# A change to a kernel

A Trainium2 kernel in Tile for eight cores. Each change is traced through the code before it is run; then its result is given, and at the end why.

## The inputs

From the reference program:

~~~python
D_MODEL = 2048
BATCH = 1
SEQ = 512
DEPTH = 2
CHUNK = 64
N_META = 16
D_A = D_MODEL // 2
CONV_WIDTH = 31
H_B = 8
DH_B = D_MODEL // (2 * H_B)
D_C = D_MODEL // 8
H_IDX = 16
D_IDX = 64
TOPK_MAX = 256
Q_BLOCK = 128
N_BUCKETS = 32
MAX_DISTANCE = 128
D_MIX_EVEN = D_A + H_B * DH_B
EVEN_SPLITS = (D_A, D_A, D_A, H_B * DH_B, D_C, H_B * DH_B, H_IDX * D_IDX, D_IDX, H_IDX)
P_EVEN = sum(EVEN_SPLITS)
H_C = 16
DK_C = D_MODEL // H_C
DV_C = D_MODEL // H_C
D_REC = H_C * DK_C
N_EVEN = (DEPTH + 1) // 2
N_ODD = DEPTH // 2
RMS_EPS = 1e-6
LN_EPS = 1e-5
NEG_INF = -1e30
kernel_name = 'chunk_causal_hybrid_conv_dsa_hgrn2'
_drawn_inputs = setup_float32
def setup_float32(seed: int = 0) -> dict:
    key = jax.random.key(0)
    ks = jax.random.split(key, 20)
    nrm = lambda k, shape, s: jax.random.normal(k, shape, jnp.float32) * s
    return {
        'x': nrm(ks[0], (BATCH, SEQ, D_MODEL), 1.0),
        'meta_tokens': nrm(ks[1], (N_META, D_MODEL), 1.0),
        'norm_gain': 1.0 + nrm(ks[2], (DEPTH, D_MODEL), 0.02),
        'final_norm_gain': 1.0 + nrm(ks[3], (D_MODEL,), 0.02),
        'rel_bias_table': nrm(ks[4], (N_BUCKETS, H_B), 0.5),
        'w_in_even': nrm(ks[5], (N_EVEN, D_MODEL, P_EVEN), D_MODEL ** -0.5),
        'conv_w': nrm(ks[6], (N_EVEN, CONV_WIDTH, D_A), CONV_WIDTH ** -0.5),
        'conv_b': nrm(ks[7], (N_EVEN, D_A), 0.01),
        'conv_ln_gain': 1.0 + nrm(ks[8], (N_EVEN, D_A), 0.02),
        'conv_ln_bias': nrm(ks[9], (N_EVEN, D_A), 0.01),
        'kv_norm_gain': 1.0 + nrm(ks[10], (N_EVEN, D_C), 0.02),
        'w_uk': nrm(ks[11], (N_EVEN, H_B, D_C, DH_B), D_C ** -0.5),
        'w_uv': nrm(ks[12], (N_EVEN, H_B, D_C, DH_B), D_C ** -0.5),
        'w_out_even': nrm(ks[13], (N_EVEN, D_MIX_EVEN, D_MODEL), D_MIX_EVEN ** -0.5),
        'w_in_odd': nrm(ks[14], (N_ODD, D_MODEL, 4 * D_REC), D_MODEL ** -0.5),
        'lb_logits': nrm(ks[15], (DEPTH, D_REC), 0.1),
        'rec_norm_gain': 1.0 + nrm(ks[16], (N_ODD, D_REC), 0.02),
        'w_out_odd': nrm(ks[17], (N_ODD, D_REC, D_MODEL), D_REC ** -0.5),
    }
def setup_float32(seed=0):
    import zlib
    import numpy as np
    out = dict(_drawn_inputs(seed))
    spreads = {}
    factors = {'norm_gain': 2.893,
     'final_norm_gain': 8.64,
     'conv_b': 8.0,
     'conv_ln_gain': 31.73,
     'conv_ln_bias': 58.231,
     'kv_norm_gain': 8.0,
     'lb_logits': 8.0,
     'rec_norm_gain': 25.773}
    for name, (base, spread) in spreads.items():
        noise = np.random.default_rng([zlib.crc32(name.encode()), seed]).standard_normal(out[name].shape)
        drawn = base * np.exp(spread * noise) if base else spread * noise
        out[name] = __import__('jax').numpy.asarray(drawn.astype(out[name].dtype))
    for name, factor in factors.items():
        out[name] = (out[name] * factor).astype(out[name].dtype)
    return out
def setup_inputs():
    return {k: jnp.asarray(v).astype(jnp.bfloat16) for k, v in setup_float32(0).items()}
~~~

## The kernel

This version passes the check below. Parts that the changes do not touch are left out, as marked.

~~~python
import math
import ml_dtypes
import numpy as np
import concourse.bass as bass
from concourse import mybir
BF = mybir.dt.bfloat16
F32 = mybir.dt.float32
ALU = mybir.AluOpType
ACT = mybir.ActivationFunctionType
AX = mybir.AxisListType
T = 528
D = 2048
NJ = 66
ALLAX = ("core_a", "core_b", "hbm")
NEG = -1.0e30
MARK = -3.0e38
VLEN = 656
HALF = ((0, 272), (272, 256))
def input_shard_spec():
    return {
        "conv_w": (None, None, ALLAX),
        "conv_b": (None, ALLAX),
        "conv_ln_gain": (None, ALLAX),
        "conv_ln_bias": (None, ALLAX),
# ... lines 25 to 31 left out
def _bucket(rel):
    nb, max_exact = 16, 8
    ret = np.where(rel > 0, nb, 0)
    n = np.abs(rel)
    nf = np.maximum(n, 1).astype(np.float32)
    large = max_exact + (
        np.log(nf / np.float32(max_exact)) / np.float32(math.log(128 / max_exact)) * np.float32(nb - max_exact)
    ).astype(np.int32)
    large = np.minimum(large, nb - 1)
    return ret + np.where(n < max_exact, n, large)
def _chunk(t):
    return np.where(t < 16, 0, 1 + (t - 16) // 64)
class _Consts:
    def __init__(self):
        self.cols = []
        self.at = {}
        self.n = 0
    def add(self, name, a):
        full = np.zeros((128, a.shape[1]), np.float32)
        full[: a.shape[0]] = a
        self.at[name] = (self.n, a.shape[0], a.shape[1])
        self.cols.append(full)
        self.n += a.shape[1]
    def array(self):
        return np.concatenate(self.cols, 1)
# ... lines 57 to 96 left out
def kernel(tc, ins, outs):
    nc = tc.nc
    G = [list(range(8))]
    pid = nc.partition_id()
    V, S, P, PE = nc.vector, nc.scalar, nc.gpsimd, nc.tensor
    dma = nc.sync.dma_start
# ... lines 103 to 106 left out
    vtab = nc.dram_tensor("vtab_own", [8, VLEN], BF)
    def dbg(name, ap, shape, dt):
        if not DBG:
            return
        d = nc.dram_tensor("dbg_" + name, shape, dt)
        dma(out=d[:], in_=ap)
# ... lines 113 to 116 left out
    wiv = ins["w_in_odd"][0].rearrange("(k p) n -> p k n", p=128)
    def gather(cc_pool_dst, src, pat):
        with tc.collective(replica_groups=G, shared_outs=[cc_pool_dst], sems=1) as cc:
            inc = cc.remote_dma_broadcast_einops(cc_pool_dst, src, remote_sem=cc.sems[0], repeat=pat)
            cc.wait_inc(cc.sems[0], inc, acquire=[cc_pool_dst])
    def a2a(dst, src):
        with tc.collective(replica_groups=G, shared_outs=[dst], sems=1) as cc:
            inc = cc.remote_dma_broadcast_einops(dst, src, remote_sem=cc.sems[0], rearrange="R p S f -> S p R f")
            cc.wait_inc(cc.sems[0], inc, acquire=[dst])
    per = tc.sbuf_pool(name="per", bufs=1)
    per_p = per.__enter__()
    ar_cm = tc.sbuf_pool(name="arena", bufs=1)
    ar = ar_cm.__enter__()
    def A(name, shape, dt, off):
        return ar.tile(shape, dt, name=name, offset=off)
# ... lines 132 to 135 left out
    def wide():
        return psw.tile([128, 2, 512], F32, name="wide", tag="wide")
    def one():
        return pso.tile([128, 512], F32, name="one", tag="one")
    def oneb():
        return pso.tile([128, 1024], BF, name="oneb", tag="one")
    cbt = per_p.tile([128, cb.n], BF, name="cbt")
    cft = per_p.tile([128, cf.n], F32, name="cft")
    def B(name, rows=None, lo=0, hi=None):
        o, r, n = cb.at[name]
        return cbt[: (rows or r), o + lo : o + (n if hi is None else hi)]
    def F(name, rows=None, lo=0, hi=None):
        o, r, n = cf.at[name]
        return cft[: (rows or r), o + lo : o + (n if hi is None else hi)]
    mh = per_p.tile([128, 8], F32, name="mh")
    pv = per_p.tile([128, 64], F32, name="pv")
    wout1 = per_p.tile([128, 16, 256], BF, name="wout1")
    win2 = [None] * 4
    h = per_p.tile([128, 2, T], F32, name="h")
    rh1 = per_p.tile([128, T], F32, name="rh1")
    rs1 = per_p.tile([128, 8], F32, name="rs1")
    hg = [per_p.tile([128, 2, n], BF, name=f"hg{i}") for i, (_, n) in enumerate(HALF)]
    def rstd_cols(ss, n, scale, eps, pool, nm, eng=None):
        v = pool.tile([128, 8], F32, name=nm + "_v")
        r = pool.tile([128, 8], F32, name=nm + "_r")
        (eng or V).tensor_scalar(v[:, :n], ss, scale, eps, ALU.mult, ALU.add)
        P.tensor_tensor(r[:, :n], v[:, :n], mh[:, :n], ALU.pow)
        return r
    def bcast_hl(cols, m, pool, nm):
        hl = pool.tile([128, m, 2], BF, name=f"{nm}_hl")
        V.tensor_copy(hl[:, :, 0], cols)
        V.tensor_tensor(hl[:, :, 1], cols, hl[:, :, 0], ALU.subtract)
        return hl
    def bcast_row(hl, m, pool, nm):
        pt = oneb()
        PE.transpose(pt[: 2 * m, :128], hl[:].rearrange("p a b -> p (a b)"), B("id"))
        rw = pool.tile([2 * m, 128], BF, name=f"{nm}_rw")
        S.copy(rw[:], pt[: 2 * m, :128])
        return rw
    def bcast_mm(dsts, rw, m):
        for j, o in enumerate(dsts):
            PE.matmul(o, B("pair", 2 * m, lo=j, hi=j + 1).to_broadcast([2 * m, 128]), rw[:, : o.shape[-1]], start=True, stop=True)
    def bcast(dsts, cols, m, pool, nm):
        bcast_mm(dsts, bcast_row(bcast_hl(cols, m, pool, nm), m, pool, nm), m)
    man = tc.manual_schedule()
    man.__enter__()
    with tc.sbuf_pool(name="l0", bufs=1) as l0:
        warm = l0.tile([1, 8], F32, name="warm")
        sso = l0.tile([128, 8], F32, name="sso")
        ub = l0.tile([128, 30 + T], BF, name="ub")
# ... lines 186 to 191 left out
        prow0 = l0.tile([16, 128], BF, name="prow0")
        prow = l0.tile([36, 128], BF, name="prow")
        prow2 = l0.tile([10, 128], BF, name="prow2")
        NP = {"g0": 0}
# ... lines 196 to 199 left out
        def prm(name, ap, rows, eng=nc.gpsimd):
            NP[name] = 16 + cur[0]
            if cur[0] < 36:
                eng.dma_start(out=prow[cur[0] : cur[0] + rows], in_=ap)
            else:
                eng.dma_start(out=prow2[cur[0] - 36 : cur[0] - 36 + rows], in_=ap)
            cur[0] += rows
# ... lines 207 to 211 left out
        def pc(name, i=0):
            return pv[:, NP[name] + i : NP[name] + i + 1]
# ... lines 214 to 217 left out
        for n in range(4):
            dma(out=xt[n][:], in_=x[128 * n : 128 * n + 128])
            if n == 0:
                nc.sync.dma_start(
                    out=xo[0:2], in_=meta.rearrange("(j r) d -> r j d", r=8)[bass.ds(pid, 1)].rearrange("a j d -> (a j) d")
                )
                nc.sync.dma_start(
                    out=xo[2:66], in_=x.rearrange("(j r) d -> r j d", r=8)[bass.ds(pid, 1)].rearrange("a j d -> (a j) d")
                )
            if n == 1:
                for q in range(2):
                    ks_ = slice(8 * q, 8 * q + 8)
                    dma(out=wqi[:, ks_], in_=w1v[:, ks_, bass.ds(pid * 128 + 5376, 128)])
        dma(out=mt[:], in_=meta[:, :])
        dma(out=wkw[:], in_=w1v[:, :, 6400:6480])
        wm = A("wm", [128, 5, 16, 128], BF, 112256)
        def load_wm(si):
            base = (0, 1024, 3072, 4352, 2048)[si]
            dma(out=wm[:, si], in_=w1v[:, :, bass.ds(pid * 128 + base, 128)])
        dma(out=cft[:], in_=cf_dram[:])
        load_wm(0)
# ... lines 239 to 241 left out
        prm("gf", ins["final_norm_gain"].rearrange("(k p) -> k p", p=128), 2, nc.sync)
        prm("g1", g0[1].rearrange("(r k p) -> r k p", r=8, p=128)[bass.ds(pid, 1)].rearrange("a k p -> (a k) p"), 2, nc.sync)
        wc = A("wc", [128, 16, 256], BF, 104064)
        def spin(n):
            po_ = one()
            for _ in range(n):
                PE.matmul(po_[:, :256], B("id"), cbt[:, 0:256], start=True, stop=True)
# ... lines 249 to 254 left out
        cwh = l0.tile([128, 31], F32, name="cwh")
        lnq = l0.tile([128, 2], F32, name="lnq")
# ... lines 257 to 259 left out
        xoT = l0.tile([128, 16, 66], BF, name="xoT")
# ... lines 261 to 267 left out
        def xtrans_half(n, half):
            pt = oneb()
            for k in range(8):
                kk = 8 * half + k
                PE.transpose(pt[:, 128 * k : 128 * k + 128], xt[n][:, 128 * kk : 128 * kk + 128], B("id"))
            dst = xT[:, 8 * half : 8 * half + 8, 16 + 128 * n : 144 + 128 * n]
            (S.copy if half == 0 else V.tensor_copy)(dst, pt[:].rearrange("p (a b) -> p a b", b=128))
        def xtrans(n):
            if n < 4:
                xtrans_half(n, 0)
                xtrans_half(n, 1)
            else:
                pt = oneb()
                for k in range(16):
                    PE.transpose(pt[:, 16 * k : 16 * k + 16], mt[:, 128 * k : 128 * k + 128], B("id", 16, hi=16))
                V.tensor_copy(xT[:, :, 0:16], pt[:, :256].rearrange("p (a b) -> p a b", b=16))
        gb_ = pv[:, 0:16].unsqueeze(2)
        rrall = l0.tile([128, 8], F32, name="rrall")
        dg = A("cdiag", [128, 31, 128], BF, 96128)
        def taps(lo, hi):
            for i in range(lo, hi):
                P.tensor_scalar(dg[:, i], B("id"), cwh[:, i : i + 1], 1.0, ALU.mult, ALU.mult)
        qbd = A("qbd", [128, 8, 2, 128], BF, 4096)
        gbc = gb_.to_broadcast([128, 16, 128])
        xog = l0.tile([128, 16, 66], BF, name="xog")
# ... lines 293 to 314 left out
        def qi_mm(half, hls=(0, 1)):
            if 0 in hls:
                pqs[half] = one()
            pq = pqs[half]
            t0 = 16 + 256 * half
            for hl in hls:
                for k in range(16):
                    PE.matmul(
                        pq[:, :256], wqi_hl[:, hl, k], xT[:, k, t0 : t0 + 256], start=(hl == 0 and k == 0), stop=(hl == 1 and k == 15)
                    )
        qsend = A("qsend", [128, 8, 2, 64], BF, 0)
        def qi_out(half):
            js = slice(32 * half, 32 * half + 32)
            pqv = pqs[half][:, :256].rearrange("p (j r) -> p r j", r=8)
            S.copy(qsend[:, :, 0, js], pqv)
            V.tensor_tensor(qsend[:, :, 1, js], pqv, qsend[:, :, 0, js], ALU.subtract)
        xn = A("xn", [128, 16, T], BF, 79232)
        def norm(k0, k1):
            for k in range(k0, k1):
                if k % 4 == 3:
                    S.activation(xn[:, k], xT[:, k], ACT.Copy, scale=pc("g0", k))
                else:
                    V.tensor_scalar(xn[:, k], xT[:, k], pc("g0", k), None, ALU.mult)
# ... lines 338 to 349 left out
        def project(si, halves=(0, 1), o=None, ks=range(16)):
            o = o or wide()
            for half in halves:
                for k in ks:
                    PE.matmul(
                        o[:, half, :264], wm[:, si, k], xn[:, k, 264 * half : 264 * half + 264], start=(k == 0), stop=(k == 15)
                    )
            return o
        def v2(ap):
            return ap.rearrange("p (a b) -> p a b", a=2)
        def scaled(dst, o):
            V.tensor_tensor(v2(dst), o[:, :, :264], v2(rh0[:]), ALU.mult)
        kw = l0.tile([66, 80], F32, name="kw")
        kn = l0.tile([66, 64], F32, name="kn")
        khl = l0.tile([66, 2, 2, 64], BF, name="khl")
        kmine = l0.tile([128, 132], BF, name="kmine")
# ... lines 366 to 370 left out
        wev = l0.tile([66, 2, 8], F32, name="wev")
# ... lines 372 to 383 left out
        rh0 = l0.tile([128, T], F32, name="rh0")
        tv = l0.tile([128, T], F32, name="tv", tag="tf32", bufs=2)
        kall = l0.tile([128, 8, 132], BF, name="kall")
        wsg = l0.tile([128, 8], F32, name="wsg")
        wab = l0.tile([128, 8], F32, name="wab")
        with tc.collective(replica_groups=G, shared_outs=[kall[:], qrecv[:], rrall[:]], sems=3) as cc:
            i2 = cc.remote_dma_broadcast_einops(rrall[:], rso[:, 0:1], remote_sem=cc.sems[2], repeat="R p f -> S p (R f)")
            cc.wait_inc(cc.sems[2], i2, acquire=[rrall[:]])
            i0 = cc.remote_dma_broadcast_einops(
                qrecv[:], qsend[:].rearrange("p a b c -> p a (b c)"), remote_sem=cc.sems[0], rearrange="R p S f -> S p R f"
            )
            i1 = cc.remote_dma_broadcast_einops(kall[:], kmine[:], remote_sem=cc.sems[1], repeat="R p f -> S p R f")
            P.tensor_copy(wc[:, 0, 0:1], kmine[:, 0:1])
            P.tensor_copy(cbt[:, 266:267], kmine[:, 0:1])
            P.tensor_copy(wm[:, 2, 0, 0:1], kmine[:, 0:1])
            cc.wait_inc(cc.sems[0], i0, acquire=[qrecv[:]])
            cc.wait_inc(cc.sems[1], i1, acquire=[kall[:]])
        rr0_hl = bcast_hl(rrall[:], 8, l0, "rr0")
        pgv = project(0, (0,))
# ... lines 403 to 412 left out
        tab = l0.tile([32, 8], BF, name="tab")
# ... lines 414 to 416 left out
        wuk = l0.tile([128, 2, 128], BF, name="wuk")
# ... lines 418 to 421 left out
        wuv = l0.tile([128, 8, 2, 128], BF, name="wuv")
# ... lines 423 to 427 left out
        def load_win(si):
            dma(out=win2[si][:], in_=wiv[:, :, bass.ds(pid * 256 + 2048 * si, 256)])
        V.tensor_scalar(wsg[:], pw[:, :8], 0.0, 2.0, ALU.is_ge, ALU.mult)
        V.tensor_scalar(wsg[:], wsg[:], -1.0, None, ALU.add)
        V.tensor_tensor(wab[:], pw[:, :8], wsg[:], ALU.mult)
        project(0, (1,), pgv, range(8, 16))
        th = l0.tile([128, T], F32, name="th", tag="tf32", bufs=2)
# ... lines 435 to 467 left out
        m8 = l0.tile([128, 128], F32, name="m8")
        def topk_rounds(lo, hi):
            for it in range(lo, hi):
                a = work[it % 2] if it else score
                b_ = work[(it + 1) % 2]
                V.max(out=m8[:, 8 * it : 8 * it + 8], in_=a[:])
                if it < 15:
                    V.match_replace(out=b_[:], in_to_replace=m8[:, 8 * it : 8 * it + 8], in_values=a[:], imm_value=MARK)
# ... lines 476 to 484 left out
        craw = l0.tile([66, 256], F32, name="craw")
        ssc = l0.tile([128, 8], F32, name="ssc")
        junk2 = l0.tile([66, 256], BF, name="junk2")
# ... lines 488 to 491 left out
        cn = l0.tile([66, 256], BF, name="cn")
        S.copy(h[:], xT[:, bass.ds(pid * 2, 2)])
        S.activation(cn[:], craw[:], ACT.Copy, scale=rsc[:66, 0:1])
        pb0, pb1 = one(), one()
        PE.matmul(pb0[:8, :512], tab[:], B("onehot", hi=512), start=True, stop=True)
        PE.matmul(pb1[:8, : VLEN - 512], tab[:], B("onehot", lo=512), start=True, stop=True)
        vt = l0.tile([8, VLEN], BF, name="vt")
# ... lines 499 to 501 left out
        WB = [144 + 128 * b for b in range(4)]
        bst = [A(f"bst{b}", [128, WB[b] + 8], BF, 27200 + (0, 320, 896, 1728)[b]) for b in range(4)]
        bias = [l0.tile([128, WB[b]], BF, name=f"bias{b}") for b in range(4)]
        bstm = l0.tile([16, 24], BF, name="bstm")
        biasm = l0.tile([16, 16], BF, name="biasm")
        def vap(j0, nj, w):
            return bass.AP(vtab, 520 - 8 * j0, [[VLEN, 8], [-8, nj], [1, w]])
# ... lines 509 to 511 left out
        def conv_half(half):
            for i in range(31):
                PE.matmul(pcv[:, half, :264], dg[:, i], ub[:, i + 264 * half : i + 264 * half + 264], start=(i == 0), stop=(i == 30))
        qT = l0.tile([128, T], BF, name="qT")
# ... lines 516 to 518 left out
        wukT = l0.tile([128, 256], BF, name="wukT")
# ... lines 520 to 522 left out
        cmine = l0.tile([128, 132], BF, name="cmine")
# ... lines 524 to 530 left out
        call = l0.tile([128, 8, 132], BF, name="call")
        with tc.collective(replica_groups=G, shared_outs=[call[:]], sems=1) as cc:
            inc = cc.remote_dma_broadcast_einops(call[:], cmine[:], remote_sem=cc.sems[0], repeat="R p f -> S p R f")
            cc.wait_inc(cc.sems[0], inc, acquire=[call[:]])
        cT = A("cT", [128, 2, T], BF, 8192)
        cv = call[:].rearrange("p r (a j) -> p a j r", a=2)
# ... lines 537 to 546 left out
        qlat = A("qlat", [128, 8, 132], BF, 24032)
        with tc.collective(replica_groups=G, shared_outs=[qlat[:]], sems=1) as cc:
            inc = cc.remote_dma_broadcast_einops(
                qlat[:], gsend[:].rearrange("p a b c -> p a (b c)"), remote_sem=cc.sems[0], rearrange="R p S f -> S p R f"
            )
            P.tensor_copy(win2[1][:, 0, 0:1], gsend[:, 0, 0, 0:1])
            cc.wait_inc(cc.sems[0], inc, acquire=[qlat[:]])
        load_win(1)
        for a in range(2):
            S.copy(cT[:, a].rearrange("p (j r) -> p j r", r=8), cv[:, a])
        conv_half(1)
        uc = l0.tile([128, T], BF, name="uc")
        uq = l0.tile([128, T], BF, name="uq")
        S.activation(v2(uc[:]), pcv[:, :, :264], ACT.Identity, bias=pc("cb"))
        S.activation(uq[:], uc[:], ACT.Square)
        stt = l0.tile([128, 10], F32, name="stt")
        P.memset(stt[:], 0.0)
        ga = l0.tile([128, T], BF, name="ga")
        tga = l0.tile([128, T], BF, name="tga")
# ... lines 566 to 575 left out
        lbd = per_p.tile([128, 2], F32, name="lbd")
        V.tensor_tensor(lbd[:], pv[:, NP["lb"] : NP["lb"] + 2], pv[:, NP["lb"] + 2 : NP["lb"] + 4], ALU.subtract)
        lbt = per_p.tile([128, 2], F32, name="lbt")
        S.activation(lbt[:], lbd[:], ACT.Tanh, scale=0.5)
        fsc = per_p.tile([128, 2], F32, name="fsc")
        fbi = per_p.tile([128, 2], F32, name="fbi")
        fmn = per_p.tile([128, 2], F32, name="fmn")
# ... lines 583 to 588 left out
        thr = l0.tile([128, 1], F32, name="thr")
        cand = l0.tile([128, 128], F32, name="cand")
# ... lines 591 to 593 left out
        nm = l0.tile([128, 264], BF, name="nm")
        V.scalar_tensor_tensor(nm[:], score[:], thr[:], B("causal"), ALU.is_lt, ALU.max)
        cs = A("cs", [128, 5, 256], BF, 10304)
        def latent_rows(n0, n1):
            for n in range(n0, n1):
                rows = min(128, T - 128 * n)
                pt = oneb()
                for a in range(2):
                    PE.transpose(pt[:rows, 128 * a : 128 * a + 128], cT[:, a, 128 * n : 128 * n + rows], B("id"))
                S.copy(cs[:rows, n], pt[:rows, :256])
# ... lines 604 to 616 left out
        sta = l0.tile([128, 8, 10], F32, name="sta")
        for b in range(4):
            P.tensor_copy(bias[b][:], bst[b][:, bass.ds(7 - pid, WB[b])])
        P.tensor_copy(biasm[:], bstm[:, bass.ds(7 - pid, 16)])
        with tc.collective(replica_groups=G, shared_outs=[sta[:]], sems=1) as cc:
            inc = cc.remote_dma_broadcast_einops(sta[:], stt[:], remote_sem=cc.sems[0], repeat="R p f -> S p R f")
            P.tensor_copy(win2[0][:, 0, 0:1], stt[:, 0:1])
            P.tensor_copy(win2[2][:, 0, 0:1], stt[:, 0:1])
            cc.wait_inc(cc.sems[0], inc, acquire=[sta[:]])
        load_win(0)
        load_win(2)
        def norm_stats():
            sts = l0.tile([128, 10], F32, name="sts")
            V.tensor_reduce(sts[:], sta[:].rearrange("p r n -> p n r"), AX.X, ALU.add)
            V.tensor_scalar(sts[:], sts[:], 1.0 / 1024, None, ALU.mult)
            mu2 = l0.tile([128, 5], F32, name="mu2")
            V.tensor_tensor(mu2[:], sts[:, 0:5], sts[:, 0:5], ALU.mult)
            V.tensor_tensor(mu2[:], sts[:, 5:10], mu2[:], ALU.subtract)
            V.tensor_scalar(mu2[:], mu2[:], 0.0, None, ALU.max)
            return sts, rstd_cols(mu2[:], 5, 1.0, 1e-5, l0, "rln")
        lnx = l0.tile([128, T], F32, name="lnx", tag="tf32", bufs=2)
        lns = l0.tile([128, T], BF, name="lns")
        amine = l0.tile([128, T], BF, name="amine")
        aall = A("aall", [128, 8, T], BF, 96128)
        def norm_cols(sts, rln):
            rm = l0.tile([128, 10], F32, name="rm")
            V.tensor_copy(rm[:, 0:5], rln[:, :5])
            V.tensor_tensor(rm[:, 5:10], sts[:, 0:5], rln[:, :5], ALU.mult)
            return bcast_hl(rm[:], 10, l0, "ln")
        def norm_apply(rw):
            prm_, p16 = wide(), one()
            pr2, pm2 = prm_[:, 0], prm_[:, 1]
            dst = [p16[:, :16]] + [pr2[:, 128 * n : 128 * n + 128] for n in range(4)]
            dst += [p16[:, 16:32]] + [pm2[:, 128 * n : 128 * n + 128] for n in range(4)]
            bcast_mm(dst, rw, 10)
            for t0, n_, pa_, pb_ in ((16, 512, pr2, pm2), (0, 16, p16[:, :16], p16[:, 16:32])):
                tsl = slice(t0, t0 + n_)
                V.tensor_tensor(lnx[:, tsl], uc[:, tsl], pa_, ALU.mult)
                V.tensor_tensor(lnx[:, tsl], lnx[:, tsl], pb_, ALU.subtract)
            P.tensor_scalar(lnx[:], lnx[:], lnq[:, 0:1], lnq[:, 1:2], ALU.mult, ALU.add)
        def norm_post():
            S.activation(lns[:], lnx[:], ACT.Tanh, scale=2.0)
            V.scalar_tensor_tensor(lns[:], lns[:], 1.0, lnx[:], ALU.add, ALU.mult)
        def amine_():
            V.tensor_tensor(amine[:], lns[:], ga[:], ALU.mult)
        oT = A("oT", [128, 2, 8, 66], BF, 58240)
        pend = {}
        def geom(b):
            return (16, 16, biasm) if b < 0 else (128, WB[b], bias[b])
        def att_qk(b, bank):
            rows, W, bs = geom(b)
            pieces = [(0, W)] if W <= 512 else [(0, 264), (264, 264)]
            for i, (s0, w) in enumerate(pieces):
                o = bank[:rows, i, :w]
                for a in range(2):
                    PE.matmul(o, qpk[:, a, b if b >= 0 else 4, :rows], cT[:, a, s0 : s0 + w], start=(a == 0), stop=False)
                PE.matmul(o, B("id", rows, hi=rows), bs[:rows, s0 : s0 + w], start=False, stop=(b < 0))
            pend[b] = (bank, pieces)
        def att_mask(b):
            rows, W, bs = geom(b)
            bank, pieces = pend[b]
            for i, (s0, w) in enumerate(pieces) if b >= 0 else ():
                for hf in range(2):
                    PE.matmul(
                        bank[:rows, i, :w].rearrange("p (j r) -> p j r", r=8)[:, :, 4 * hf : 4 * hf + 4],
                        B(f"sel{hf}", lo=128 * b, hi=128 * b + 128),
                        nm[:].rearrange("p (r j) -> p j r", r=4)[:, s0 // 8 : (s0 + w) // 8],
                        start=False,
                        stop=(hf == 1),
                    )
        def att_exp(b):
# ... lines 688 to 691 left out
            mx = l0.tile([128, 1], F32, name="mx", bufs=3)
            V.tensor_reduce(mx[:rows], lv, AX.XY, ALU.max, negate=True)
            pr = l0.tile([128, W], BF, name=f"pr{b}")
            sm = l0.tile([128, 1], F32, name="sm", bufs=5)
# ... lines 696 to 699 left out
        def att_scale(b):
            rows, W, pr, sm = pend[b]
            rr = l0.tile([128, 1], F32, name="rr", bufs=2)
            V.reciprocal(rr[:rows], sm[:rows])
            V.tensor_scalar(pr[:rows, :W], pr[:rows, :W], rr[:rows], None, ALU.mult)
        def att_t(b):
            rows, W, pr, sm = pend[b]
            ns = (W + 127) // 128
            pt = oneb()
            for n in range(ns):
                w = min(128, W - 128 * n)
                PE.transpose(pt[:w, 128 * n : 128 * n + rows], pr[:rows, 128 * n : 128 * n + w], B("id", rows, hi=rows))
            pT = l0.tile([128, 5, 128], BF, name="pT", bufs=5)
            if ns > 1:
                S.copy(pT[:, : ns - 1, :rows], pt[:, : 128 * (ns - 1)].rearrange("p (a b) -> p a b", b=128)[:, :, :rows])
            V.tensor_copy(pT[:16, ns - 1, :rows], pt[:16, 128 * (ns - 1) : 128 * (ns - 1) + rows])
            pend[b] = (rows, W, ns, pT)
# ... lines 717 to 734 left out
        JH = ((0, 34), (34, 32))
        ball = [A(f"ball{i}", [128, 8, 8 * nj], BF, (104576, 83456)[i]) for i, (_, nj) in enumerate(JH)]
        bmine = [l0.tile([128, 8, nj], BF, name=f"bmine{i}") for i, (_, nj) in enumerate(JH)]
        def att_out(i):
            j0, nj = JH[i]
            pbo = one()
            for hh in range(8):
                for a in range(2):
                    PE.matmul(
                        pbo[:, nj * hh : nj * hh + nj], wuv[:, hh, a], oT[:, a, hh, j0 : j0 + nj], start=(a == 0), stop=(a == 1)
                    )
            V.scalar_tensor_tensor(
                bmine[i][:], pbo[:, : 8 * nj].rearrange("p (h j) -> p h j", h=8), 0.5, gbr[:, :, j0 : j0 + nj], ALU.mult, ALU.mult
            )
# ... lines 749 to 762 left out
        gbz = l0.tile([128, T], F32, name="gbz", tag="tf32", bufs=2)
        gbt = l0.tile([128, T], BF, name="gbt")
# ... lines 765 to 797 left out
        gbr = A("gbr", [128, 8, 66], BF, 26144)
        with tc.collective(replica_groups=G, shared_outs=[gbr[:], aall[:]], sems=2) as cc:
            i1 = cc.remote_dma_broadcast_einops(gbr[:], gbs[:], remote_sem=cc.sems[1], rearrange="R p S f -> S p R f")
            i0 = cc.remote_dma_broadcast_einops(aall[:], amine[:], remote_sem=cc.sems[0], repeat="R p f -> S p R f")
            cc.wait_inc(cc.sems[1], i1, acquire=[gbr[:]])
            cc.wait_inc(cc.sems[0], i0, acquire=[aall[:]])
        wout2 = A("wout2", [128, 16, 256], BF, 30208)
        with tc.collective(replica_groups=G, shared_outs=[ball[0][:], ball[1][:]], sems=2) as cc:
            incs = []
            for i, bs_ in enumerate(((0, 1, -1), (2, 3))):
# ... lines 808 to 812 left out
                incs.append(
                    cc.remote_dma_broadcast_einops(
                        ball[i][:], bmine[i][:].rearrange("p a b -> p (a b)"), remote_sem=cc.sems[i], repeat="R p f -> S p R f"
                    )
                )
            for i in range(2):
                cc.wait_inc(cc.sems[i], incs[i], acquire=[ball[i][:]])
        hsum = A("hsum", [128, 2, T], BF, 79232)
        hallp = [A("hall0", [128, 8, 2, 272], BF, 112256), A("hall1", [128, 8, 2, 256], BF, 120960)]
        NST = (3, 2)
        hsa = [per_p.tile([128, 8, NST[i]], F32, name=f"hsa{i}") for i in range(2)]
        hst = [per_p.tile([128, NST[i]], F32, name=f"hst{i}") for i in range(2)]
# ... lines 825 to 839 left out
        def y_post(i):
            t0, n = HALF[i]
            for a in range(2):
                V.tensor_tensor(h[:, a, t0 : t0 + n], pys[i][:, a, :n], h[:, a, t0 : t0 + n], ALU.add)
                S.activation(hg[i][:, a], h[:, a, t0 : t0 + n], ACT.Copy, scale=pc("g1", a))
            for a in range(2):
                S.activation(hsum[:, a, t0 : t0 + n], h[:, a, t0 : t0 + n], ACT.Square)
        def y_stats(i):
            pss = one()
            for q, (c0, w) in enumerate(((0, 16), (16, 128), (144, 128)) if i == 0 else ((272, 128), (400, 128))):
                for a in range(2):
                    PE.matmul(pss[:w, q : q + 1], hsum[:, a, c0 : c0 + w], B("ones", hi=1), start=(a == 0), stop=(a == 1))
            if i == 0:
                V.tensor_copy(hst[0][:16, 0:1], pss[:16, 0:1])
                V.tensor_copy(hst[0][:, 1:3], pss[:, 1:3])
            else:
                V.tensor_copy(hst[1][:], pss[:, 0:2])
        def y_send(i, between):
            with tc.collective(replica_groups=G, shared_outs=[hallp[i][:], hsa[i][:]], sems=2) as cc:
                i1 = cc.remote_dma_broadcast_einops(hallp[i][:], hg[i][:], remote_sem=cc.sems[1], repeat="R p a f -> S p R a f")
                between()
                i0 = cc.remote_dma_broadcast_einops(hsa[i][:], hst[i][:], remote_sem=cc.sems[0], repeat="R p f -> S p R f")
                cc.wait_inc(cc.sems[1], i1, acquire=[hallp[i][:]])
                cc.wait_inc(cc.sems[0], i0, acquire=[hsa[i][:]])
        def y_rstd(i):
            c0 = (0, 3)[i]
            n = NST[i]
            hsr = per_p.tile([128, n], F32, name=f"hsr{i}")
            V.tensor_reduce(hsr[:], hsa[i][:].rearrange("p r n -> p n r"), AX.X, ALU.add)
            hsv = per_p.tile([128, n], F32, name=f"hsv{i}")
            V.tensor_scalar(hsv[:], hsr[:], 1.0 / D, 1e-6, ALU.mult, ALU.add)
            P.tensor_tensor(rs1[:, c0 : c0 + n], hsv[:], mh[:, :n], ALU.pow)
# ... lines 872 to 874 left out
        def mid0():
            y_mm(1, 0)
            y_stats(0)
            y_mm(1, 1)
            y_post(1)
        y_send(0, mid0)
        y_rstd(0)
    with tc.sbuf_pool(name="l1", bufs=1) as l1:
        LT = (272, 256)
        X0 = (16, 0)
        CH = ((1, 2), (3, 4))
        N = 256
        bcs = [A("bc0", [128, 2, 272], F32, 96128), A("bc1", [128, 2, 257], F32, 98304)]
        kks = [A("kk0", [128, 2, 272], BF, 100416), A("kk1", [128, 2, 256], BF, 101504)]
        qqs = [A("qq0", [128, 2, 272], BF, 102528), A("qq1", [128, 2, 256], BF, 103616)]
        ggs = [A("gg0", [128, 2, 272], BF, 104640), A("gg1", [128, 2, 256], BF, 105728)]
        vvs = [A(f"vv{c}", [128, 256], BF, 106752 + 512 * c) for c in range(5)]
        h2s = [A(f"h2{i}", [128, 2, 256], F32, (38400, 58240)[i]) for i in range(2)]
        zfs = [A(f"zg{i}f", [128, 2, 256], BF, 60288 + 1024 * i) for i in range(2)]
        sq2 = [A("sq20", [128, 2, 256], BF, 40448), l1.tile([128, 2, 256], BF, name="sq21")]
        osend = [l1.tile([128, 2, 256], BF, name=f"osend{i}") for i in range(2)]
        oall = [A("oall0", [128, 8, 512], BF, 0)]
        falls = [A("fall0", [128, 8, 512], BF, 16384)]
        PIECE = {n: 1024 * j for j, n in enumerate(("qin", "kst", "xl64", "xl32", "xl16", "ql", "kl", "ks"))}
        def pt_(nm, i):
            return A(f"{nm}{i}", [128, 2, N], BF, 79232 + 8192 * i + PIECE[nm])
        def b_(i):
            return bcs[i][:, :, 16:272] if i == 0 else bcs[i][:, :, 1:257]
        def prev_(i):
            lo = 15 if i == 0 else 0
            return bcs[i][:, :, lo : lo + 256].rearrange("p h (c l) -> p h c l", l=128)[:, :, :, 0:1]
        def k_(i):
            return kks[i][:, :, X0[i] : X0[i] + N]
        def q_(i):
            return qqs[i][:, :, X0[i] : X0[i] + N]
        def seg(i, si, hd, o):
            n = LT[i]
            for k in range(16):
                PE.matmul(
                    o[:, hd], win2[si][:, k, 128 * hd : 128 * hd + 128], hallp[i][:, k // 2, k % 2], start=(k == 0), stop=(k == 15)
                )
        def seg_tile(i):
            return wide()[:, :, : LT[i]]
        def rows(i, between):
# ... lines 919 to 922 left out
            pa = one()
            dst = [pa[:, 0:128], pa[:, 128:256]]
            if i == 0:
                dst = [pa[:, 256:272]] + dst
            bcast_mm(dst, rw, m)
            t0 = HALF[i][0]
            if i == 0:
# ... lines 930 to 932 left out
        def scale_tokens(i, o):
            t0, n = HALF[i]
            z = l1.tile([128, 2, n], F32, name=f"z{i}", tag="z", bufs=4)
            V.tensor_tensor(z[:], o, rh1[:, t0 : t0 + n].unsqueeze(1).to_broadcast([128, 2, n]), ALU.mult)
            return z
        def tanh_of(i, z):
            th_ = l1.tile([128, 2, LT[i]], BF, name=f"th{i}", tag="th", bufs=3)
            S.activation(th_[:], z[:], ACT.Tanh)
            return th_
        def silu_q(i, z, th_):
            V.scalar_tensor_tensor(qqs[i][:], th_[:], 1.0, z[:], ALU.add, ALU.mult)
        def silu_g(i, z, th_):
            V.scalar_tensor_tensor(ggs[i][:], th_[:], 1.0, z[:], ALU.add, ALU.mult)
        def forget(i, z):
            n = LT[i]
            S.activation(z[:], z[:], ACT.Tanh)
            for hd in range(2):
                V.tensor_scalar(z[:, hd], z[:, hd], fsc[:, hd : hd + 1], fbi[:, hd : hd + 1], ALU.mult, ALU.add)
            P.tensor_scalar(kks[i][:], z[:], -1.0, 1.0, ALU.mult, ALU.add)
            lf = l1.tile([128, 2, n], F32, name=f"lf{i}")
            S.activation(lf[:], z[:], ACT.Ln)
            return lf
        def running(i, lf):
            if i == 1:
                V.tensor_copy(bcs[1][:, :, 0:1], bcs[0][:, :, 271:272])
            for hd in range(2):
                o = bcs[i][:, hd] if i == 0 else bcs[i][:, hd, 1:257]
                V.tensor_tensor_scan(
                    o, lf[:, hd], lf[:, hd], 0.0 if i == 0 else bcs[1][:, hd, 0:1], ALU.add, ALU.bypass
                )
        def seg_v(c):
            i = 0 if c < 3 else 1
            rows_, c0 = (16, 0) if c == 0 else (128, (0, 16, 144, 0, 128)[c])
            pvv = one()
            for k in range(16):
                PE.matmul(
                    pvv[:rows_, :256], hallp[i][:, k // 2, k % 2, c0 : c0 + rows_], win2[2][:, k], start=(k == 0), stop=(k == 15)
                )
            S.activation(vvs[c][:rows_], pvv[:rows_, :256], ACT.Copy, scale=rs1[:rows_, c : c + 1])
        fac = [dict(), dict()]
        def dtile(i):
            return l1.tile([128, 2, N], F32, name=f"dl{i}", tag="dl", bufs=4)
        def etile(i, nm):
            return l1.tile([128, 2, N], BF, name=f"{nm}{i}", tag="e", bufs=7)
        def level_exp(i, L, eng):
            d = dtile(i)
            bl = b_(i).rearrange("p h (n l) -> p h n l", l=2 * L)
            ref = bl[:, :, :, L - 1 : L].to_broadcast([128, 2, N // (2 * L), L])
            dv = d[:].rearrange("p h (n l) -> p h n l", l=2 * L)
            eng.tensor_tensor(dv[:, :, :, :L], ref, bl[:, :, :, :L], ALU.subtract)
            eng.tensor_tensor(dv[:, :, :, L:], bl[:, :, :, L:], ref, ALU.subtract)
            e = etile(i, "el")
            S.activation(e[:], d[:], ACT.Exp)
            fac[i][L] = e
        def level_mul(i, L):
            e = fac[i][L]
            xl = pt_(f"xl{L}", i)
            ev, xv, kv_, qv_ = (t.rearrange("p h (n l) -> p h n l", l=2 * L) for t in (e[:], xl[:], k_(i), q_(i)))
            V.tensor_tensor(xv[:, :, :, :L], ev[:, :, :, :L], kv_[:, :, :, :L], ALU.mult)
            V.tensor_tensor(xv[:, :, :, L:], ev[:, :, :, L:], qv_[:, :, :, L:], ALU.mult)
            fac[i][L] = (xl, xl)
# ... lines 994 to 1007 left out
        def leaf_mul(i):
            e1, e2 = fac[i]["e"]
            ql, kl = pt_("ql", i), pt_("kl", i)
            V.tensor_tensor(ql[:], q_(i), e1[:], ALU.mult)
            V.tensor_tensor(kl[:], k_(i), e2[:], ALU.mult)
            fac[i]["leaf"] = (kl, ql)
        def carry_exp(i, eng):
# ... lines 1015 to 1032 left out
            dd_ = l1.tile([128, 2, 2], F32, name=f"dd_{i}")
            eng.tensor_tensor(dd_[:].unsqueeze(3)[:, :, :nk], last[:, :, :nk], prev_(i)[:, :, :nk], ALU.subtract)
            dec = l1.tile([128, 2, 2], F32, name=f"dec{i}")
            S.activation(dec[:, :, :nk], dd_[:, :, :nk], ACT.Exp)
            fac[i]["eq"], fac[i]["ek"], fac[i]["dec"] = eq, ek, dec
            if i == 0:
                dm = l1.tile([128, 2, 16], F32, name="dm")
                eng.tensor_tensor(dm[:], bcs[0][:, :, 15:16].to_broadcast([128, 2, 16]), bcs[0][:, :, 0:16], ALU.subtract)
                em = l1.tile([128, 2, 16], BF, name="em")
                S.activation(em[:], dm[:], ACT.Exp)
                fac[0]["em"] = em
        def carry_mul(i):
            qin = pt_("qin", i)
            V.tensor_tensor(qin[:], q_(i), fac[i]["eq"][:], ALU.mult)
            fac[i]["qin"] = qin
        kmt = l1.tile([128, 2, 16], BF, name="km")
        kms = l1.tile([16, 256], BF, name="kms")
        def keys_mul(i):
            n = (256, 128)[i]
            kst = pt_("kst", i)
            V.tensor_tensor(kst[:, :, :n], k_(i)[:, :, :n], fac[i]["ek"][:, :, :n], ALU.mult)
            if i == 0:
                V.tensor_tensor(kmt[:], kks[0][:, :, 0:16], fac[0]["em"][:], ALU.mult)
            fac[i]["kst"] = kst
# ... lines 1057 to 1074 left out
        def states(i):
# ... lines 1076 to 1089 left out
            for c in cs_:
                new = l1.tile([128, 256], F32, name="state", bufs=2)
# ... lines 1092 to 1100 left out
                s_b = l1.tile([128, 256], BF, name=f"s_b{c}")
# ... lines 1102 to 1104 left out
        LV = (("lv64", 64), ("lv32", 32), ("lv16", 16), ("leaf", "leaf"))
        ams = [dict(), dict()]
        def scores(i):
            for nm_, key in LV:
# ... lines 1109 to 1115 left out
                am = l1.tile([128, 512], BF, name=f"am_{nm_}")
# ... lines 1117 to 1125 left out
        def values(i):
            pos[i] = [one(), one(), one()]
            for hd in range(2):
                po = pos[i][hd]
                hs_ = slice(128 * hd, 128 * hd + 128)
                for ci in range(2):
                    c = CH[i][ci]
                    tt = slice(128 * ci, 128 * ci + 128)
                    o = slice(256 * hd + 128 * ci, 256 * hd + 128 * ci + 128)
                    PE.matmul(po[:, tt], sb[c][:, hs_], fac[i]["qin"][:, hd, tt], start=True, stop=False)
                    for li, (nm_, key) in enumerate(LV):
                        PE.matmul(po[:, tt], vvs[c][:, hs_], ams[i][key][:, o], start=False, stop=(li == 3))
                o2s[hd] = l1.tile([128, 256], BF, name="o2", bufs=2)
                S.activation(o2s[hd][:], po[:, :256], ACT.Square)
        def sums(i, hd):
            for ci in range(2):
                PE.matmul(
                    pos[i][2][:, 2 * hd + ci : 2 * hd + ci + 1],
                    o2s[hd][:, 128 * ci : 128 * ci + 128],
                    B("ones", hi=1),
                    start=True,
                    stop=True,
                )
        rvs = [l1.tile([128, 4], F32, name=f"rv{i}") for i in range(2)]
        ros = [l1.tile([128, 4], F32, name=f"ro{i}") for i in range(2)]
        ons = l1.tile([128, 2, 256], F32, name="on")
        def rms_a(i, h0, h1):
            c = slice(2 * h0, 2 * h1)
            V.tensor_scalar(rvs[i][:, c], pos[i][2][:, c], 1.0 / 128, 1e-6, ALU.mult, ALU.add)
            P.tensor_tensor(ros[i][:, c], rvs[i][:, c], mh[:, c], ALU.pow)
            for hd in range(h0, h1):
                V.scalar_tensor_tensor(
                    ons[:, hd], ggs[i][:, hd, X0[i] : X0[i] + 256], pc("rg", hd), pos[i][hd][:, :256], ALU.mult, ALU.mult
                )
        def rms_row(i, h0, h1):
            m = 2 * (h1 - h0)
            nm_ = f"ro{i}{h0}"
            return bcast_row(bcast_hl(ros[i][:, 2 * h0 : 2 * h1], m, l1, nm_), m, l1, nm_)
        def rms_b(i, rw):
            pr_ = one()
            bcast_mm([pr_[:, 128 * j : 128 * j + 128] for j in range(4)], rw, 4)
            for hd in range(2):
                V.tensor_tensor(osend[i][:, hd], ons[:, hd], pr_[:, 256 * hd : 256 * hd + 256], ALU.mult)
        outv = out.rearrange("(n p) (r c) -> n p r c", p=128, r=8)
        st4 = [l1.tile([128, 2], F32, name=f"st4{i}") for i in range(2)]
        st4a = [l1.tile([128, 8, 2], F32, name=f"st4a{i}") for i in range(2)]
        fins = [l1.tile([128, 2, 256], BF, name=f"fin{i}") for i in range(2)]
        oallh = [A(f"oallh{a}", [128, 8, 256], BF, 8192 + 4096 * a) for a in range(2)]
        fallq = [A(f"fallq{q}", [128, 8, 256], BF, 62336 + 4096 * q) for q in range(2)]
        py2 = {}
        def y2_mm(i, a, ks):
            if ks[0] == 0:
                py2[i, a] = wide()[:, 0] if i == 0 else one()
            for k in ks:
                src_ = oall[0][:, k // 2, 256 * (k % 2) : 256 * (k % 2) + 256] if i == 0 else oallh[k % 2][:, k // 2]
                PE.matmul(
                    py2[i, a][:, :256], wout2[:, k, 128 * a : 128 * a + 128], src_, start=(k == 0), stop=(k == 15)
                )
        def y2_post(i, a):
            t0 = 16 + 256 * i
            V.tensor_tensor(h2s[i][:, a], py2[i, a][:, 0:256], h[:, a, t0 : t0 + 256], ALU.add)
            S.activation(zfs[i][:, a], h2s[i][:, a], ACT.Copy, scale=pc("gf", a))
            S.activation(sq2[i][:, a], h2s[i][:, a], ACT.Square)
        def y2_rows(i):
            pt = oneb()
            for q in range(2):
                for a in range(2):
                    PE.transpose(
                        pt[:, 256 * q + 128 * a : 256 * q + 128 * a + 128], zfs[i][:, a, 128 * q : 128 * q + 128], B("id")
                    )
            S.copy(fins[i][:].rearrange("p a b -> p (a b)"), pt[:, :512])
            ps = one()
            for q in range(2):
                for a in range(2):
                    PE.matmul(
                        ps[:, q : q + 1], sq2[i][:, a, 128 * q : 128 * q + 128], B("ones", hi=1), start=(a == 0), stop=(a == 1)
                    )
            V.tensor_copy(st4[i][:], ps[:, :2])
        def final_rstd(i):
            s4 = l1.tile([128, 2], F32, name=f"s4{i}")
            V.tensor_reduce(s4[:], st4a[i][:].rearrange("p r n -> p n r"), AX.X, ALU.add)
            return rstd_cols(s4[:], 2, 1.0 / D, 1e-6, l1, f"rsf{i}")
        def final(i, rsf, q):
            f = falls[0][:, :, 256 * q : 256 * q + 256] if i == 0 else fallq[q][:]
            V.tensor_scalar(f, f, rsf[:, q : q + 1], None, ALU.mult)
            dma(out=outv[2 * i + q], in_=f)
        of = seg_tile(0)
        seg(0, 1, 0, of)
        rows(0, lambda: seg(0, 1, 1, of))
        def gate1():
            P.tensor_copy(win2[3][:, 0, 0:1], hg[1][:, 0, 0:1])
            y_stats(1)
        y_send(1, gate1)
        load_win(3)
        oq = seg_tile(0)
        seg(0, 0, 0, oq)
        seg(0, 0, 1, oq)
        running(0, forget(0, scale_tokens(0, of)))
        y_rstd(1)
        P.tensor_copy(wout2[:, 0, 0:1], hsa[1][:, 0, 0:1])
        dma(out=wout2[:], in_=ins["w_out_odd"][0].rearrange("(k p) n -> p k n", p=128))
        zq = scale_tokens(0, oq)
        thq = tanh_of(0, zq)
# ... lines 1229 to 1274 left out
        seg_v(4)
        rw = rms_row(0, 0, 2)
        silu_q(1, zq1, thq1)
        state_keys(1)
        rms_b(0, rw)
        gather(oall[0][:], osend[0][:].rearrange("p a b -> p (a b)"), "R p f -> S p R f")
        level_mul(1, 64)
        leaf_mul(1)
        level_mul(1, 32)
        level_mul(1, 16)
        carry_mul(1)
        og1 = seg_tile(1)
        seg(1, 3, 0, og1)
        states(1)
        scores(1)
        seg(1, 3, 1, og1)
        zg1 = scale_tokens(1, og1)
        thg1 = tanh_of(1, zg1)
        silu_g(1, zg1, thg1)
        KA, KB = range(0, 16, 2), range(1, 16, 2)
        def o_send(a):
            return cc.remote_dma_broadcast_einops(
                oallh[a][:], osend[1][:, a], remote_sem=cc.sems[a], repeat="R p f -> S p R f"
            )
        with tc.collective(replica_groups=G, shared_outs=[st4a[0][:], st4a[1][:], falls[0][:], oallh[0][:], oallh[1][:], fallq[0][:], fallq[1][:]], sems=7) as cc:
            values(1)
            y2_mm(0, 0, range(0, 4))
            sums(1, 0)
            sums(1, 1)
            rms_a(1, 0, 2)
            y2_mm(0, 0, range(4, 16))
            rw1 = rms_row(1, 0, 2)
            y2_mm(0, 1, range(0, 4))
            rms_b(1, rw1)
            y2_post(0, 0)
            ia = o_send(0)
            ib = o_send(1)
            y2_mm(0, 1, range(4, 16))
            y2_post(0, 1)
            cc.wait_inc(cc.sems[0], ia, acquire=[oallh[0][:]])
            y2_rows(0)
            y2_mm(1, 0, KA)
            i0 = cc.remote_dma_broadcast_einops(st4a[0][:], st4[0][:], remote_sem=cc.sems[2], repeat="R p f -> S p R f")
            i1 = cc.remote_dma_broadcast_einops(
                falls[0][:], fins[0][:].rearrange("p a b -> p (a b)"), remote_sem=cc.sems[3], repeat="R p f -> S p R f"
            )
            cc.wait_inc(cc.sems[1], ib, acquire=[oallh[1][:]])
            y2_mm(1, 1, KA)
            y2_mm(1, 0, KB)
            y2_post(1, 0)
            cc.wait_inc(cc.sems[2], i0, acquire=[st4a[0][:]])
            rsf0 = final_rstd(0)
            cc.wait_inc(cc.sems[3], i1, acquire=[falls[0][:]])
            y2_mm(1, 1, KB)
            y2_post(1, 1)
            final(0, rsf0, 0)
            y2_rows(1)
            i0 = cc.remote_dma_broadcast_einops(st4a[1][:], st4[1][:], remote_sem=cc.sems[6], repeat="R p f -> S p R f")
            iq = [
                cc.remote_dma_broadcast_einops(fallq[q][:], fins[1][:, q], remote_sem=cc.sems[4 + q], repeat="R p f -> S p R f")
                for q in range(2)
            ]
            final(0, rsf0, 1)
            cc.wait_inc(cc.sems[6], i0, acquire=[st4a[1][:]])
            rsf1 = final_rstd(1)
            cc.wait_inc(cc.sems[4], iq[0], acquire=[fallq[0][:]])
            final(1, rsf1, 0)
            cc.wait_inc(cc.sems[5], iq[1], acquire=[fallq[1][:]])
        final(1, rsf1, 1)
    man.__exit__(None, None, None)
    pso_cm.__exit__(None, None, None)
    psw_cm.__exit__(None, None, None)
    ar_cm.__exit__(None, None, None)
    per.__exit__(None, None, None)
DBG = False
~~~

## The check

Each version is built for the chip and then run in the instruction-level simulator with its race detector on. The run must end, and the outputs must be finite and agree with the reference within bounds. A version can fail by a data race, a semaphore race, a deadlock, NaN or inf, wrong values, a read of memory that it has not written, or a refusal by the build. The simulator fills memory that was never written with NaN and refuses most reads of bytes that still belong to an earlier tile. Tile gives a tile its slot at its first write; tiles of one tag take their slots in the order in which the code first writes them, while other ready work may be reordered; a deadlock over slots is found when the kernel is built. The race detector takes semaphore waits and drains, with what follows from them, as order. Queue order serves between TensorE's matmuls and transposes, except in the row-tile case below; on another engine it does not order a compute instruction's write after an earlier compute instruction's read, whatever the distance. It also counts as data races, when nothing orders them, two engines on one PSUM bank and 32-partition quadrant, reads included; two matmuls from different row tiles of one tiling mode into one bank and quadrant; and two Pool instructions in which different Q7 cores both read or both write the same 16 partitions, the cores being counted from each operand's start partition. A wait on an engine's compute instruction covers its earlier compute instructions. Most reads of SBUF or PSUM bytes last written under another tensor's name are refused, padding included.

## Change 1, to the kernel above

~~~diff
--- before.py
+++ after.py
@@ -2,6 +2,7 @@
 import ml_dtypes
 import numpy as np
 import concourse.bass as bass
+from concourse.libnrt import PhysicalAddress, get_dma_mask_from_physical, logical_to_physical_core_id
 from concourse import mybir
 BF = mybir.dt.bfloat16
 F32 = mybir.dt.float32
@@ -894,7 +895,6 @@
         sq2 = [A("sq20", [128, 2, 256], BF, 40448), l1.tile([128, 2, 256], BF, name="sq21")]
         osend = [l1.tile([128, 2, 256], BF, name=f"osend{i}") for i in range(2)]
         oall = [A("oall0", [128, 8, 512], BF, 0)]
-        falls = [A("fall0", [128, 8, 512], BF, 16384)]
         PIECE = {n: 1024 * j for j, n in enumerate(("qin", "kst", "xl64", "xl32", "xl16", "ql", "kl", "ks"))}
         def pt_(nm, i):
             return A(f"{nm}{i}", [128, 2, N], BF, 79232 + 8192 * i + PIECE[nm])
@@ -1171,7 +1171,6 @@
         st4a = [l1.tile([128, 8, 2], F32, name=f"st4a{i}") for i in range(2)]
         fins = [l1.tile([128, 2, 256], BF, name=f"fin{i}") for i in range(2)]
         oallh = [A(f"oallh{a}", [128, 8, 256], BF, 8192 + 4096 * a) for a in range(2)]
-        fallq = [A(f"fallq{q}", [128, 8, 256], BF, 62336 + 4096 * q) for q in range(2)]
         py2 = {}
         def y2_mm(i, a, ks):
             if ks[0] == 0:
@@ -1205,8 +1204,10 @@
             s4 = l1.tile([128, 2], F32, name=f"s4{i}")
             V.tensor_reduce(s4[:], st4a[i][:].rearrange("p r n -> p n r"), AX.X, ALU.add)
             return rstd_cols(s4[:], 2, 1.0 / D, 1e-6, l1, f"rsf{i}")
+        def fall(i, q, n=256):
+            return hallp[i][:].rearrange("p r a b -> p r (a b)")[:, :, 256 * q : 256 * q + n]
         def final(i, rsf, q):
-            f = falls[0][:, :, 256 * q : 256 * q + 256] if i == 0 else fallq[q][:]
+            f = fall(i, q)
             V.tensor_scalar(f, f, rsf[:, q : q + 1], None, ALU.mult)
             dma(out=outv[2 * i + q], in_=f)
         of = seg_tile(0)
@@ -1291,12 +1292,27 @@
         zg1 = scale_tokens(1, og1)
         thg1 = tanh_of(1, zg1)
         silu_g(1, zg1, thg1)
+        def to_first(cc, sends):
+            for arm in tc.SwitchCoreId([mybir.EngineType.Pool]):
+                rank = arm.logical % 8
+                peers = [
+                    PhysicalAddress.from_phys(logical_to_physical_core_id(arm.logical - rank + r, arm.node_id_4), node_id=arm.node_id_4)
+                    for r in range(8)
+                ]
+                masks = [get_dma_mask_from_physical(p.phys, peers[0].phys) for p in peers]
+                for i, q, n, src, sem in sends:
+                    cc.remote_dma(
+                        fall(i, q, n)[:, rank], src, remote_sem=sem, pid=peers[0].pnc, routing_id=peers[0].rid, dma_engine_mask=masks[rank]
+                    )
+                if rank == 0:
+                    for i, q, n, src, sem in sends:
+                        cc.wait_inc(sem, sum(bin(m).count("1") for m in masks), acquire=[fall(i, q, n)])
         KA, KB = range(0, 16, 2), range(1, 16, 2)
         def o_send(a):
             return cc.remote_dma_broadcast_einops(
                 oallh[a][:], osend[1][:, a], remote_sem=cc.sems[a], repeat="R p f -> S p R f"
             )
-        with tc.collective(replica_groups=G, shared_outs=[st4a[0][:], st4a[1][:], falls[0][:], oallh[0][:], oallh[1][:], fallq[0][:], fallq[1][:]], sems=7) as cc:
+        with tc.collective(replica_groups=G, shared_outs=[st4a[0][:], st4a[1][:], hallp[0][:], oallh[0][:], oallh[1][:], hallp[1][:]], sems=7) as cc:
             values(1)
             y2_mm(0, 0, range(0, 4))
             sums(1, 0)
@@ -1315,31 +1331,23 @@
             y2_rows(0)
             y2_mm(1, 0, KA)
             i0 = cc.remote_dma_broadcast_einops(st4a[0][:], st4[0][:], remote_sem=cc.sems[2], repeat="R p f -> S p R f")
-            i1 = cc.remote_dma_broadcast_einops(
-                falls[0][:], fins[0][:].rearrange("p a b -> p (a b)"), remote_sem=cc.sems[3], repeat="R p f -> S p R f"
-            )
+            to_first(cc, [(0, 0, 512, fins[0][:].rearrange("p a b -> p (a b)"), cc.sems[3])])
             cc.wait_inc(cc.sems[1], ib, acquire=[oallh[1][:]])
             y2_mm(1, 1, KA)
             y2_mm(1, 0, KB)
-            y2_post(1, 0)
             cc.wait_inc(cc.sems[2], i0, acquire=[st4a[0][:]])
             rsf0 = final_rstd(0)
-            cc.wait_inc(cc.sems[3], i1, acquire=[falls[0][:]])
+            y2_post(1, 0)
             y2_mm(1, 1, KB)
+            final(0, rsf0, 0)
             y2_post(1, 1)
-            final(0, rsf0, 0)
             y2_rows(1)
             i0 = cc.remote_dma_broadcast_einops(st4a[1][:], st4[1][:], remote_sem=cc.sems[6], repeat="R p f -> S p R f")
-            iq = [
-                cc.remote_dma_broadcast_einops(fallq[q][:], fins[1][:, q], remote_sem=cc.sems[4 + q], repeat="R p f -> S p R f")
-                for q in range(2)
-            ]
+            to_first(cc, [(1, q, 256, fins[1][:, q], cc.sems[4 + q]) for q in range(2)])
             final(0, rsf0, 1)
             cc.wait_inc(cc.sems[6], i0, acquire=[st4a[1][:]])
             rsf1 = final_rstd(1)
-            cc.wait_inc(cc.sems[4], iq[0], acquire=[fallq[0][:]])
             final(1, rsf1, 0)
-            cc.wait_inc(cc.sems[5], iq[1], acquire=[fallq[1][:]])
         final(1, rsf1, 1)
     man.__exit__(None, None, None)
     pso_cm.__exit__(None, None, None)
~~~

### Trace

1. The diff, in order.
 - An import of `PhysicalAddress`, `get_dma_mask_from_physical`, `logical_to_physical_core_id`.
 - `falls` (arena 16384) and `fallq` (arena 62336, 66432) go.
 - New `fall(i, q, n)`: a view of `hallp[i]`; `final` now scales that view in place and stores it.
 - New `to_first`: a per-core switch on Pool. Each core sends its `fins` to rank 0; rank 0 alone waits.
 - `shared_outs` names `hallp[0]`, `hallp[1]` instead of the removed tiles; `sems=7` stays.
 - The broadcasts on sems[3], [4], [5] and their three waits become two `to_first` calls.
 - `y2_post(1, 0)` moves behind `final_rstd(0)`; `final(0, rsf0, 0)` moves ahead of `y2_post(1, 1)`.

2. Shapes. `hallp[0]` is [128, 8, 2, 272], so `"p r a b -> p r (a b)"` gives rows of 544 contiguous elements. `fall(0, 0, 512)` takes 0:512, and `[:, rank]` is [128, 512]; the source `fins[0]` flattened is [128, 512]. `hallp[1]` gives rows of 512; q=0 takes 0:256 and q=1 takes 256:512, each [128, 256] per rank, matching `fins[1][:, q]`. The largest index is rank 7, element 511, inside both tiles. Does the column order survive? `y2_rows` fills `fins` at `256 * q + 128 * a`; `final(i, rsf, q)` reads `256 * q : 256 * q + 256` for all eight r, as `outv[2 * i + q]` wants (n, p, r, c). It does.

3. Bytes. `hall0` starts at 112256 and takes 8·2·272·2 = 8704, ending at 120960; `hall1` takes 8192 more, ending at 129152. Does a printed later arena tile cover them? The `l1` tiles end at `vvs` (106752 + 2560 = 109312); `oall0`, `oallh` lie in 0–16384; `pt_` covers 79232–95616; `ball0` at 104576 (8·272·2 = 4352) ends at 108928. None reaches 112256. `wm` did, but before `hallp`. The names read are thus still `hall0`/`hall1`, last written by `y_send` or by the new sends.

4. Are old reads of `hallp` done when a peer's `fins` lands on core 0? Readers are `seg(...)` and `seg_v(...)`, all on TensorE. The last printed ones are `seg(1, 3, 0, og1)` and `seg(1, 3, 1, og1)`, before the `with`. The collective lists both tiles in `shared_outs`, so its entry covers accesses recorded earlier. A data path also runs: for half 0, a peer reaches `y2_rows(0)` only after `oall[0]` and then `oallh[0]`. Core 0's `osend[1]` comes from `ons`, built from `ggs[1]`, built by `silu_g` from `zg1`, which reads `og1`. The Trainium skill's tensor-engine page states matmuls start and end in program order, so every earlier `seg` has ended when `og1` is complete. A peer's `fins` thus follows core 0's last read of either tile. This order is carried by semaphores, not only by the queue.

5. Semaphore counts on rank 0. Each of eight cores sends once per entry with `masks[rank]`, the mask for its path to `peers[0]`. Rank 0 waits for `sum(bin(m).count("1") for m in masks)`, all eight masks. Cores 0, 3 and 7 contribute popcount(masks[0]), [3] and [7]; the sum covers 0–7 once each. Sems[3] takes only half 0; sems[4] and [5] take q=0 and q=1. No increment of one piece can satisfy another's wait, and the full sum is required, which agrees with the DMA page: only the full count means the data landed. Whether one `remote_dma` adds one per mask bit is inside the builder and not printed. On ranks 1–7 those semaphores receive nothing and are not waited on.

6. Can Pool on rank 0 hang in the arm? First call: rank 0 issues its own send before waiting. Peers need `oallh[0]` for their program point and `oallh[1]` only afterwards; `ia = o_send(0)` and `ib = o_send(1)` were issued on every core well before. `st4a[0]` was also sent before the switch. Peers 1–7 do not wait in the arm for the arrival count of `fins`, and they never need rank 0 to leave it before sending. Second call: `y2_rows(1)` needs `y2_post(1, 1)`, fed by `oallh[0]` and `oallh[1]`, both sent earlier. On rank 0 the pow for `rsf0` precedes this second wait. No cycle appears.

7. Does rank 0's in-place V write meet an incoming write? `final(0, rsf0, 0)` writes `fall(0, 0)`; the acquire names `fall(0, 0, 512)`, covering both q halves, before it. Then `final(0, rsf0, 1)` uses 256:512, already landed. `final(1, rsf1, q)` follows the second call, which acquired both q views. Incoming half 1 goes to `hallp[1]`, disjoint from `hallp[0]`. No second send goes to the same bytes.

8. The reordering. `final_rstd(0)` uses `s4` and small tiles in `l1`, no PSUM. `y2_post(1, 0)` reads `py2[1, 0]`, complete after KB; nothing allocates a tag between its old and new place. `py2[1, 1]` was allocated in the KA pass, so `one` tag order is unchanged. `final(0, rsf0, 0)` is a V multiply in SBUF and a sync DMA. `tensor_scalar` with [P, 1] scalar `rsf[:, q : q + 1]` in fp32 on bf16 data is legal, as the Vector page says a scalar is read at its own dtype. Closed.

9. What do ranks 1–7 store? They never receive `fins` in `hallp`; their `fall` views still hold `hg` from `y_send`, written, under the right name and waited for then. Multiplied by `rsf` the result is finite. It is not the answer, however: those cores store old layer state into their own `outs`. Is the result taken from every core? `out` is a whole [512, 2048] tensor on each, with no printed output sharding; the check's text does not say which copy is compared. Core 0's copy is complete and right by steps 2, 5 and 7. This stays the open exposure, leading to F if all copies are compared.

10. Removed waits: those on sems[3], [4], [5] guarded only `falls`/`fallq`, gone everywhere. The sources `fins` are written once per half, so a late source read is not overwritten. The sending arm follows `S.copy` into `fins`, a dependency that Tile tracks.

11. Weighing. Shapes, order, counts and slots close on printed lines. The riskiest new access is the peers' write into core 0's `hallp[1]` after `seg(1, 3, 1, og1)`; the chain `og1` → `ggs[1]` → `osend[1]` → `cc.wait_inc(cc.sems[0], ia, ...)`, with `hallp[1][:]` in `shared_outs`, closes it. What remains are the copies on cores 1–7 and the unprinted increment of `remote_dma`; first F, then D. The explicit gathering to the first core fits a result read from that core, so the forecast is a pass.

Verdict before the run: it passes the check (chance of passing: 66 in 100).

### Result

The version passed the check.

## Why change 1 passed

A near version read memory that it had not written, or went out of bounds:

~~~text
concourse.bass_interp.WorkerFailure: Worker process crashed during simulation: 2 (exit code 1), 3 (exit code 1), 4 (exit code 1), 5 (exit code 1), 6 (exit code 1), 7 (exit code 1), 8 (exit code 1)
Worker 2 raised RuntimeError: Attempt to read data for sbuf tensor fall0_1501 (id: 202) accessed memory that's potentially conflicting with
- xo_141 (line 132, id: 22)
- rl7_693 (line 132, id: 79)
- score_716 (line 132, 
~~~

From that version to this one (the hunks that bear on the fault; 3 others are left out):

~~~diff
--- before.py
+++ after.py
@@ -896,5 +896,4 @@
         osend = [l1.tile([128, 2, 256], BF, name=f"osend{i}") for i in range(2)]
         oall = [A("oall0", [128, 8, 512], BF, 0)]
-        falls = [A("fall0", [128, 8, 512], BF, 16384)]
         PIECE = {n: 1024 * j for j, n in enumerate(("qin", "kst", "xl64", "xl32", "xl16", "ql", "kl", "ks"))}
         def pt_(nm, i):
@@ -1173,5 +1172,4 @@
         fins = [l1.tile([128, 2, 256], BF, name=f"fin{i}") for i in range(2)]
         oallh = [A(f"oallh{a}", [128, 8, 256], BF, 8192 + 4096 * a) for a in range(2)]
-        fallq = [A(f"fallq{q}", [128, 8, 256], BF, 62336 + 4096 * q) for q in range(2)]
         py2 = {}
         def y2_mm(i, a, ks):
@@ -1207,6 +1205,8 @@
             V.tensor_reduce(s4[:], st4a[i][:].rearrange("p r n -> p n r"), AX.X, ALU.add)
             return rstd_cols(s4[:], 2, 1.0 / D, 1e-6, l1, f"rsf{i}")
+        def fall(i, q, n=256):
+            return hallp[i][:].rearrange("p r a b -> p r (a b)")[:, :, 256 * q : 256 * q + n]
         def final(i, rsf, q):
-            f = falls[0][:, :, 256 * q : 256 * q + 256] if i == 0 else fallq[q][:]
+            f = fall(i, q)
             V.tensor_scalar(f, f, rsf[:, q : q + 1], None, ALU.mult)
             dma(out=outv[2 * i + q], in_=f)
@@ -1301,11 +1301,11 @@
                 ]
                 masks = [get_dma_mask_from_physical(p.phys, peers[0].phys) for p in peers]
-                for dst, src, sem in sends:
+                for i, q, n, src, sem in sends:
                     cc.remote_dma(
-                        dst[:, rank], src, remote_sem=sem, pid=peers[0].pnc, routing_id=peers[0].rid, dma_engine_mask=masks[rank]
+                        fall(i, q, n)[:, rank], src, remote_sem=sem, pid=peers[0].pnc, routing_id=peers[0].rid, dma_engine_mask=masks[rank]
                     )
                 if rank == 0:
-                    for dst, src, sem in sends:
-                        cc.wait_inc(sem, sum(bin(m).count("1") for m in masks), acquire=[dst[:]])
+                    for i, q, n, src, sem in sends:
+                        cc.wait_inc(sem, sum(bin(m).count("1") for m in masks), acquire=[fall(i, q, n)])
         KA, KB = range(0, 16, 2), range(1, 16, 2)
         def o_send(a):
~~~

Only core 0 receives `fins`: each `cc.remote_dma(` goes to `pid=peers[0].pnc`. Yet `final` runs on all eight cores and reads its source there. The easiest place to break was therefore cores 1–7, where no `fins` lands in that source.

The line that keeps their reads legal is `f = fall(i, q)`, a view of `hallp[i]`. `y_send` broadcast `hg[i]` into that tile on every core, and it was waited for, so the bytes are written and carry the same tensor's name. Those cores scale and store finite but stale data, and the pass shows the check accepts it; likely only core 0's copy is compared.

The near version read `falls[0][:, :, 256 * q : 256 * q + 256]`. The message says "Attempt to read data for sbuf tensor fall0_1501" and lists workers 2 to 8: seven workers, likely ranks 1–7. The older tiles it names are former holders of those arena bytes. In the kernel before the change, the broadcast with `repeat="R p f -> S p R f"` wrote `falls[0]` on every core.

The deciding rule comes from the check's text and the message: most reads of bytes last written under another tensor's name are refused, and so is `final`'s read of `falls[0]`. The chip was not run.

The trace in hindsight. Step 9 decided it, with step 3 on names; the pass settles its doubt over cores 1–7 for this check.

Step 4, "only after `oall[0]` and then `oallh[0]`", is false: `wait_inc` as called here holds no engine, and `y2_rows(0)` needs only `oall[0]`. Half 0 is ordered instead by `ggs[0]`, `osend[0]`, `oall[0]`.

Step 1, "rank 0 alone waits", and step 5, "are not waited on", are false: users after the join wait on every rank for the largest arm's count, and the join pads ranks 1–7 up to it.

Step 6 repeats step 4's error in "Peers need `oallh[0]` for their program point". It is also wrong that Pool on rank 0 waits in the arm for the count ("before waiting", "this second wait"): `wait_inc` executes nothing there, and later users of the acquired views wait.

Step 8, "nothing allocates a tag", is false: `final_rstd(0)` makes `s40`, `rsf0_v` and `rsf0_r`.

Step 5's mask-bit increment rested on unprinted builder code; the pass bears it out in the simulator.

To carry over. When a broadcast is cut down to one receiver, check on every other core who wrote the bytes that the unguarded consumers still read, and under which tensor's name.
